# A change to a kernel

A Trainium2 kernel in Tile. Each change is traced through the code before it is run; then its result is given, and at the end why.

## The inputs

From the reference program:

~~~python
D_MODEL = 1024
BATCH = 1
SEQ = 1024
DEPTH = 1
GRID_W = 64
CTX_LEN = 256
N_MOD = 6
EPS = 1e-6
NEG_INF = -1e30
HEAD_DIM = 64
NA_WIDTH = D_MODEL // 2
NA_HEADS = NA_WIDTH // HEAD_DIM
LRU_WIDTH = D_MODEL // 4
LRU_HEADS = 4
LRU_BLOCK = LRU_WIDTH // LRU_HEADS
SC_WIDTH = D_MODEL - NA_WIDTH - LRU_WIDTH
COL_Q = 0
COL_K = COL_Q + NA_WIDTH
COL_V = COL_K + NA_WIDTH
COL_RX = COL_V + NA_WIDTH
COL_RG = COL_RX + LRU_WIDTH
COL_SB = COL_RG + LRU_WIDTH
COL_SC = COL_SB + SC_WIDTH
COL_SX = COL_SC + SC_WIDTH
IN_WIDTH = COL_SX + SC_WIDTH
LRU_CONV = 4
LRU_CONV_LEFT = 2
RG_C = 8.0
SC_CONV = 3
SC_CONV_LEFT = 1
WIN_R = 8
WIN_C = 16
Q_COLS = 16
K_COLS = 32
N_EXPERTS = 16
N_GROUPS = 4
E_PER_GROUP = N_EXPERTS // N_GROUPS
TOP_K = 2
D_EXPERT = 512
kernel_name = 'hybrid_na_rglru_shortconv_moe_dit'
~~~

The reference program's inputs, by name, type and shape:

~~~text
x: float32 [1, 1024, 1024]
c: float32 [1, 1024]
ctx: float32 [1, 256, 1024]
c_ctx: float32 [1024]
w_ada: float32 [1, 1024, 6144]
b_ada: float32 [1, 6144]
norm_mix_g: float32 [1, 1024]
w_in: float32 [1, 1024, 2816]
lru_conv_w: float32 [1, 4, 256]
lru_conv_b: float32 [1, 256]
rg_w: float32 [1, 2, 2, 4, 64, 64]
rg_b: float32 [1, 2, 2, 256]
rg_lam: float32 [1, 2, 256]
na_rpb: float32 [1, 8, 15, 31]
sc_conv_w: float32 [1, 3, 256]
sc_conv_b: float32 [1, 256]
mix_out_g: float32 [1, 1024]
w_out: float32 [1, 1024, 1024]
norm_ffn_g: float32 [1, 1024]
w_router: float32 [1024, 16]
b_router: float32 [16]
w_gate: float32 [1, 16, 1024, 512]
w_up: float32 [1, 16, 1024, 512]
w_down: float32 [1, 16, 512, 1024]
final_g: float32 [1024]
~~~

## The kernel

This version passes the check below. Parts that the changes do not touch are left out, as marked.

~~~python
from contextlib import ExitStack
import numpy as np
import concourse.bass as bass
import concourse.tile as tile
from concourse import mybir
F32 = mybir.dt.float32
F32R = mybir.dt.float32r
I32 = mybir.dt.int32
U32 = mybir.dt.uint32
AF = mybir.ActivationFunctionType
ALU = mybir.AluOpType
AX = mybir.AxisListType
PSUM = bass.MemoryType.PSUM
DRAM = bass.MemoryType.DRAM
P = 128
D = 1024
KD = D // P
T = 1024
C = 256
TA = T + C
TL = T + 2 * P
NE = 16
# ... lines 23 to 35 left out
def rev(ap):
    dims = [list(d) for d in ap.ap]
# ... lines 38 to 46 left out
class Kernel:
    def __init__(self, tc, a, dbg=None):
        self.tc, self.nc, self.a, self.dbg = tc, tc.nc, a, dbg or {}
        self.V, self.S, self.G, self.E = self.nc.vector, self.nc.scalar, self.nc.gpsimd, self.nc.tensor
# ... lines 51 to 55 left out
    def load(self, out, in_, eng=None):
        return (eng or self.nc.sync).dma_start(out=out, in_=in_)
# ... lines 58 to 64 left out
    def rsqrt_mean(self, ms, n):
        self.V.tensor_scalar(ms, ms, 1.0 / n, EPS, op0=ALU.mult, op1=ALU.add)
        self.G.tensor_tensor(out=ms, in0=ms, in1=self.half[:, 0:1].to_broadcast(list(ms.shape)), op=ALU.pow)
    def run(self):
        tc, nc, a, V = self.tc, self.nc, self.a, self.V
        with ExitStack() as es:
            const = es.enter_context(self.pool("const", bufs=1))
            dram = es.enter_context(self.pool("dram", space=DRAM, bufs=1))
            vec = const.tile([P, P], F32, name="vec")
            V.memset(vec, 0.0)
            self.load(vec[0:V_N, :], a["vecs"])
            cst = self.cst = const.tile([P, C_N], F32, name="cst")
            self.load(cst, a["cst"])
            self.vec = vec
# ... lines 79 to 82 left out
            self.vt = const.tile([P, P], F32, name="vt")
# ... lines 84 to 86 left out
            self.over, self.done, self.order, self.cnts = (const.tile([1, n], I32, name=c) for c, n in (
                ("over", NE), ("done", NE), ("order", NE), ("cnts", 7)))
# ... lines 89 to 92 left out
            self.mod_d = dram.tile([4, D], F32, name="mod_d")
            self.acc_d = dram.tile([T + P, D], F32, name="acc_d")
            self.h2_d = dram.tile([T, D], F32, name="h2_d")
            self.list_d = dram.tile([NE * TL, 2], I32, name="list_d")
# ... lines 97 to 117 left out
    def start(self):
        a, V, S, G, E = self.a, self.V, self.S, self.G, self.E
        ident, vt, sil = self.ident, self.vt, self.sil
        self.win, self.ws, self.acc = {}, {}, {}
        with self.pool("xp", side="right") as xp:
# ... lines 123 to 142 left out
            E.transpose(pv[:, 0:P], self.vec, ident)
            V.tensor_copy(vt, pv[:, 0:P])
            sg = self.lc
            S.activation(sg, vt[:, 0:16], AF.Exp, scale=-1.0)
            V.tensor_scalar_add(sg, sg, 1.0)
            V.reciprocal(sg, sg)
            V.tensor_mul(sil, vt[:, 0:16], sg)
# ... lines 150 to 162 left out
            def weigh(j):
# ... lines 164 to 168 left out
                for w, k0 in ((1, KA + KG), (0, 0)):
                    V.tensor_scalar_mul(mc[w], wk(k0), sv(w, k0))
                    for k in range(k0 + 1, KV):
                        V.scalar_tensor_tensor(out=mc[w], in0=wk(k), scalar=sv(w, k), in1=mc[w], op0=ALU.mult, op1=ALU.add)
                for k in range(KA, KA + KG):
                    G.tensor_scalar_mul(mt[0][:, 0], wk(k), sv(1, k))
                    G.tensor_add(out=mc[1], in0=mc[1], in1=mt[0][:, 0])
                for k in range(KA):
                    G.tensor_add(out=mc[1], in0=mc[1], in1=mt[1][:, k])
# ... lines 178 to 187 left out
            def mods(j, pm):
                md = xp.tile([P, 2, 2], F32, name="md", bufs=2)
                V.tensor_tensor(out=md, in0=pm, in1=vt[:, V_BA + j:V_BA + 16:8, None].to_broadcast([P, 2, 2]), op=ALU.add)
                am = xp.tile([P, 2], F32, name="am", bufs=3)
                V.tensor_scalar(am, md[:, 1, :], 1.0, vt[:, V_GM + j:V_GM + j + 1], op0=ALU.add, op1=ALU.mult)
# ... lines 193 to 221 left out
            self.split_w(0, G)
# ... lines 223 to 227 left out
            self.split_w(1, G)
# ... lines 229 to 265 left out
    def steps(self, i, g, k0, k1):
# ... lines 267 to 271 left out
        for k in range(k0, k1):
            r = self.hc[k] if g == 2 else self.h[k][:, :, o:o + n]
            for q, (l, m) in enumerate(((whi, 0), (whi, 1), (wlo, 0))):
                self.E.matmul(ps[:, 0:n], l[:, k, :], r[:, m, :], start=(k == 0 and q == 0), stop=(k == KD - 1 and q == 2))
        return o, n, ps[:, 0:n]
    def lru_consts(self):
        a, V, S, G, vt, lc = self.a, self.V, self.S, self.G, self.vt, self.lc
        z, u, s, q = (lc[:, 4 * i:4 * i + 4] for i in range(4))
        V.tensor_scalar_mul(z, vt[:, V_LAM:V_LAM + 4], -1.0)
        V.scalar_tensor_tensor(out=u, in0=z, scalar=-1.0, in1=z, op0=ALU.mult, op1=ALU.min)
# ... lines 282 to 292 left out
        V.scalar_tensor_tensor(out=q, in0=q, scalar=2.0, in1=z, op0=ALU.mult, op1=ALU.add)
        V.tensor_scalar_mul(lc[:, 0:4], q, 4.0)
        V.tensor_scalar_mul(lc[:, 4:8], q, -4.0)
        V.tensor_scalar_mul(self.hb, vt[:, V_RB:V_RB + 8], 0.5)
        gw = self.gw = self.vp.tile([P, 8, P], F32, name="gw", bufs=1)
        G.memset(gw, 0.0)
# ... lines 299 to 301 left out
    def inproj(self, hc_es):
        a, V, S, G, E = self.a, self.V, self.S, self.G, self.E
        vt, lc, hb, ones, ident = self.vt, self.lc, self.hb, self.ones, self.ident
# ... lines 305 to 310 left out
        def pump(*queues):
            for tasks in queues:
                for t in list(tasks):
                    if next(t, 0) == 0:
# ... lines 315 to 318 left out
        def conv(ch, rx):
            xc = free.pop(0)
            xcs[ch] = xc
            V.tensor_scalar(xc[:, 0:LW], rx[:, 0:LW], vt[:, V_CW + ch:V_CW + ch + 1], vt[:, V_CB + ch:V_CB + ch + 1],
                            op0=ALU.mult, op1=ALU.add)
            for k in range(1, 4):
                w = vt[:, V_CW + 2 * k + ch:V_CW + 2 * k + ch + 1]
                V.scalar_tensor_tensor(out=xc[:, 0:LW], in0=rx[:, k:k + LW], scalar=w, in1=xc[:, 0:LW], op0=ALU.mult, op1=ALU.add)
            free.append(rx)
        def lru(ch, d):
# ... lines 329 to 331 left out
            bufs = [free.pop(0) for _ in range(4)]
# ... lines 333 to 343 left out
            V.scalar_tensor_tensor(out=ti, in0=ti, scalar=1.0, in1=xc[:, 0:n], op0=ALU.add, op1=ALU.mult)
            yield 1
            S.activation(tr, av, AF.Square)
            V.scalar_tensor_tensor(out=th, in0=tr, scalar=1.0, in1=th, op0=ALU.add, op1=ALU.mult)
# ... lines 348 to 351 left out
            V.tensor_tensor_scan(out=r(tr[:, 1026:1282]), data0=r(av[:, 1026:1282]), data1=r(ti[:, 1026:1282]), initial=0.0,
                                 op0=ALU.mult, op1=ALU.add)
            h0 = tr[:, 1026:1027] if d else tr[:, 1281:1282]
            V.tensor_tensor_scan(out=r(th[:, 0:T]), data0=r(av[:, 0:T]), data1=r(ti[:, 0:T]), initial=h0,
                                 op0=ALU.mult, op1=ALU.add)
            yield 1
            if d:
                y = ylru[ch]
                G.tensor_add(out=y[:, 0:T], in0=y[:, 0:T], in1=th[:, 0:T])
# ... lines 361 to 365 left out
        def lrus():
            for _ in range(1):
# ... lines 368 to 371 left out
        def gelu(ch, x):
# ... lines 373 to 377 left out
            V.tensor_scalar(w, w, 0.044715, 1.0, op0=ALU.mult, op1=ALU.add)
            G.tensor_mul(out=w, in0=w, in1=xv)
            yield 1
            S.activation(w, w, AF.Tanh, scale=GELU_C)
            V.scalar_tensor_tensor(out=w, in0=w, scalar=1.0, in1=xv, op0=ALU.add, op1=ALU.mult)
# ... lines 383 to 386 left out
        def norm(ys, base):
            while len(free) < 4 or (base == 0 and not all(gelu_done)):
                yield 1
            sq = [free.pop(0) for _ in ys]
            for ch in range(2):
                S.activation(sq[ch][:, 0:T], ys[ch][:, 0:T], AF.Square)
            G.tensor_add(out=sq[0][:, 0:T], in0=sq[0][:, 0:T], in1=sq[1][:, 0:T])
# ... lines 394 to 399 left out
            V.tensor_scalar(rc, pn, 1.0 / 256, EPS, op0=ALU.mult, op1=ALU.add)
            G.tensor_tensor(out=rc, in0=rc, in1=self.half[:, 0:1].to_broadcast([P, 8]), op=ALU.pow)
            yield 1
            hl = [[sq[ch], free.pop(0)] for ch in range(2)]
            for hh in range(2):
                pr = self.psu.tile([P, 512], F32, name="ps")
                for t in range(4):
                    E.matmul(pr[:, t * P:(t + 1) * P], rc[:, hh * 4 + t:hh * 4 + t + 1].to_broadcast([P, P]), ident,
                             start=True, stop=True)
                for ch in range(2):
                    y = ys[ch][:, hh * 512:hh * 512 + 512]
                    V.scalar_tensor_tensor(out=y, in0=y, scalar=vt[:, V_MG + base + ch:V_MG + base + ch + 1],
# ... lines 412 to 425 left out
        def mod_rows():
# ... lines 427 to 436 left out
            for p in range(4):
                acc = self.mo.tile([P, D], F32, name="macc")
                row = self.mo.tile([1, D], F32, name="mrow")
                self.load(row, a["b_row"][:, (p + 2) * D:(p + 3) * D])
                for k in range(KD):
# ... lines 442 to 445 left out
                    else:
                        V.scalar_tensor_tensor(out=acc, in0=wa, scalar=self.sil[:, k:k + 1], in1=acc, op0=ALU.mult, op1=ALU.add)
# ... lines 448 to 452 left out
                G.tensor_sub(out=lo, in0=acc, in1=hi.bitcast(F32))
                yield 1
                for hh in range(2):
                    cs = slice(hh * 512, hh * 512 + 512)
                    pr = self.psu.tile([P, 512], F32, name="ps")
                    for i, x in enumerate((hi, lo)):
                        E.matmul(pr[0:1, :], one, x[:, cs], start=(i == 0), stop=(i == 1))
                    V.tensor_add(row[:, cs], pr[0:1, :], row[:, cs])
                self.load(self.mod_d[p:p + 1, :], row)
                yield 1
        def bias_table():
            for ty, s in enumerate((15, 7, -1)):
# ... lines 465 to 488 left out
        rxs = [free.pop(0) for _ in range(2)]
# ... lines 490 to 509 left out
        for ch in range(2):
            pb, sx = free.pop(0), free.pop(0)
            p, y = pb, sx
            V.memset(p[:, 0:1], 0.0)
            V.memset(p[:, T + 1:T + 2], 0.0)
            b = 2 + 3 * ch
            block(b, lambda g, o, n, ps: S.copy(sx[:, o:o + n], ps))
            block(b + 1, lambda g, o, n, ps: V.tensor_mul(p[:, 1 + o:1 + o + n], ps, sx[:, o:o + n]))
            V.tensor_scalar(y[:, 0:T], p[:, 0:T], vt[:, V_SW + ch:V_SW + ch + 1], vt[:, V_SB + ch:V_SB + ch + 1],
                            op0=ALU.mult, op1=ALU.add)
            for k in range(1, 3):
                w = vt[:, V_SW + 2 * k + ch:V_SW + 2 * k + ch + 1]
                V.scalar_tensor_tensor(out=y[:, 0:T], in0=p[:, k:k + T], scalar=w, in1=y[:, 0:T], op0=ALU.mult, op1=ALU.add)
            block(b + 2, lambda g, o, n, ps: V.tensor_mul(y[:, o:o + n], ps, y[:, o:o + n]))
            ysc[ch] = y
            free.append(pb)
        gx = [free.pop(0) for _ in range(2)]
        side.append(norm(ysc, 2))
        for ch in range(2):
            x = gx[ch]
            block(8 + ch, lambda g, o, n, ps: S.copy(x[:, o:o + n], ps))
            side.append(gelu(ch, x))
        side.append(norm(ylru, 0))
        def ev_v(ch):
            pend = []
            def transposes():
                o, n, vT = pend.pop()
                pt = self.pst.tile([P, 512], F32, name="pt")
                for i in range(n // P):
                    E.transpose(pt[:, i * P:(i + 1) * P], vT[:, i * P:(i + 1) * P], ident)
                nb = n // P
                vo = vos[0][:, 0:T].bitcast(F32R).rearrange("p (b j d) -> p b j d", j=2, d=64)
                vos.append(vos.pop(0))
                pv = pt[:, 0:n].rearrange("p (b d) -> p b d", d=64)
                S.copy(vo[:, 0:2 * nb, 0, :], pv)
                V.tensor_sub(vo[:, 0:2 * nb, 1, :], pv, vo[:, 0:2 * nb, 0, :].bitcast(F32))
                self.load(self.v_d[o:o + n, 2 * ch:2 * ch + 2].rearrange("(b p) h j d -> p b (h j d)", p=P),
                          vo[:, 0:2 * nb].rearrange("p (b h) j d -> p b (h j d)", h=2).bitcast(F32))
            def ev(g, o, n, ps):
                if pend:
                    transposes()
                vT = self.vp.tile([P, 512], F32, name="vT", bufs=2)
                S.copy(vT[:, 0:n], ps)
                pend.append((o, n, vT))
            return ev, transposes
        flush = None
        vos = [free.pop(0) for _ in range(3)]
        for ch in range(4):
            ev, fl = ev_v(ch)
            def evac(g, o, n, ps):
                nonlocal flush
                if g == 0 and flush:
                    flush()
                    flush = None
                ev(g, o, n, ps)
            block(10 + ch, evac)
            flush = fl
        flush()
# ... lines 568 to 573 stand in the diff
        for ch in range(4):
            def ev(g, o, n, ps):
                for b in range(2):
                    h, r, q = 2 * ch + b, slice(64 * b, 64 * b + 64), slice(64 - 64 * b, 128 - 64 * b)
                    kx = self.kxc[h // 4][:, h % 4] if g == 2 else self.kx[h][:, o:o + n]
                    S.copy(kx[r], ps[r])
                    V.tensor_sub(kx[q], ps[r], kx[r].bitcast(F32))
            block(14 + ch, ev)
        drain(late)
        hc_es.close()
        qp = self.kq_es.enter_context(self.pool("qp", side="right", bufs=1))
        qs = [lambda dt, i=i: qp.tile([P, D], dt, name=f"q{i}") for i in range(16)]
        self.qs = [[qs[8 * j + i](F32R) for i in range(8)] for j in range(2)]
        self.kq = ks[:8] + qs[8:15] + qs[:8] + qs[15:] + ks[8:]
        self.ep = self.ep_es.enter_context(self.pool("ep", side="right", bufs=1))
        self.masks, self.bts = {}, []
        self.bias_tile(self.ep)
        self.mask(0)
        self.bias(0)
        for ch in range(4):
            def ev(g, o, n, ps):
                for b in range(2):
                    qh, ql = (x[2 * ch + b] for x in self.qs)
                    r = slice(64 * b, 64 * b + 64)
                    hv = tiled(qh[r], g)
                    S.copy(hv, grid(ps[r]))
                    V.tensor_sub(tiled(ql[r], g), grid(ps[r]), hv.bitcast(F32))
            block(18 + ch, ev)
            for b in range(2):
                r, q = slice(64 * b, 64 * b + 64), slice(64 - 64 * b, 128 - 64 * b)
                for x in self.qs:
                    x = x[2 * ch + b].bitcast(F32)
                    self.load(x[q], x[r])
    def bias_tile(self, pool):
        bt = pool.tile([P, 2, D], F32, name=f"bt{len(self.bts)}")
        self.G.memset(bt[:, :, 384:640], 0.0)
        self.bts.append(bt)
    def mask(self, n):
        self.masks[n] = self.ep.tile([P, 2, 384], F32, name="mask")
        for g in range(2):
            self.load(self.masks[n][:, g], self.a["mask"][3 * g + TY[n]])
    def bias(self, p):
        n, h, bt = p // 4, 2 * (p % 4), self.bts[p % 2]
        for g in range(2):
            o = (128, 0)[g]
            v = bass.AP(tensor=bt.tensor, offset=bt[:, g, 0:1].offset, ap=[list(bt.ap[0]), [640, 2], [1, 384]])
            self.load(v, self.b_d[h:h + 2, TY[n], :, o:o + 384].rearrange("h p k -> p h k"))
            self.G.tensor_add(out=v, in0=v, in1=self.masks[n][:, g:g + 1].to_broadcast([P, 2, 384]))
    def attention(self):
        a, V, S, G, E = self.a, self.V, self.S, self.G, self.E
        ident = self.ident
        ii = self.cst[:, C_II:C_II + 64]
        self.bp_es, self.ps_es = ExitStack(), ExitStack()
        bp = self.bp_es.enter_context(self.pool("bp", bufs=1))
        self.block = lambda i, dt: bp.tile([P, D], dt, name=f"block{i}")
        self.blocks = [None] * 8
        self.bias_tile(self.ep_es.enter_context(self.pool("ep2", side="right", bufs=1)))
# ... lines 631 to 633 left out
        with self.pool("ap") as ap:
            grow = ap.tile([P, 512], F32, name="grow", bufs=1)
            vc = ap.tile([P, 2, 8, P], F32R, name="vc", bufs=1)
            vws, ys, lss, pys, phs, sms, pts, pvs, yTs = ({} for _ in range(9))
# ... lines 638 to 645 left out
            def scores(u, g):
# ... lines 647 to 658 left out
                V.tensor_tensor_reduce(out=sm, in0=ps[:, all_], in1=self.bts[(u // 2) % 2][:, g, b0:b0 + 640], op0=ALU.add,
# ... lines 660 to 678 left out
            def values(u, part):
# ... lines 680 to 688 left out
                for q, (pp, m, w, b0, b1) in enumerate(jobs):
# ... lines 690 to 695 left out
                    else:
                        x = pp[:, 0, b0]
                        mv = bass.AP(tensor=x.tensor, offset=x.offset, ap=[list(x.ap[0]), [(5 + b1 - b0) * P, 2], [1, P]])
# ... lines 699 to 703 left out
            def back(u):
                n, h = divmod(u, 8)
                if h % 4 == 0:
                    pys[n] = psy.tile([P, 2, 4, 64], F32, name="py")
# ... lines 708 to 711 left out
                if h % 4 == 3:
# ... lines 713 to 715 left out
                    V.tensor_tensor(out=ys[n].rearrange("p g (h d) -> p g h d", d=64)[:, :, hs], in0=pys[n],
                                    in1=ls[:, :, hs, None].to_broadcast([P, 2, 4, 64]), op=ALU.mult)
            nms = {}
            def norm(n, g):
                y = ys[n][:, g]
                self.show("yna", y, 2 * n + g)
                ms = nms[n, g] = ap.tile([P, 1], F32, name="ms")
                S.activation(ap.tile([P, 640], F32, name="sm", bufs=3)[:, 0:512], y, AF.Square, accum_out=ms)
                self.rsqrt_mean(ms, 512)
            def norm2(n, g):
                y = ys[n][:, g]
                V.scalar_tensor_tensor(out=y, in0=y, scalar=nms.pop((n, g)), in1=grow, op0=ALU.mult, op1=ALU.mult)
            def norm3(n, g):
                y = ys[n][:, g]
                yn = self.block(4, F32R) if n == 3 and g else ap.tile([P, D], F32R, name="yn", bufs=1)
                yn = [yn[:, j * 512:j * 512 + 512].rearrange("p (b q) -> p b q", q=P) for j in range(2)]
                pt = pss.tile([P, 1024], F32, name="ps")
                for b in range(4):
                    E.transpose(pt[:, b * P:(b + 1) * P], y[:, b * P:(b + 1) * P], ident)
                yv = [t.rearrange("p b q -> p (b q)") for t in yn]
                self.split(yv[0], yv[1], pt[:, 0:512])
                c = (2 * n + g) * P
                for j in range(2):
                    self.load(self.y_d[j][0:512, c:c + P].rearrange("(b p) q -> p b q", p=P), yn[j].bitcast(F32))
            self.load(vc.bitcast(F32), self.v_d[T:TA].rearrange("(b p) h j d -> p b h (j d)", p=P))
            windows(0)
            self.load(grow, a["mg"][:, 0:512].to_broadcast([P, 512]))
            last = 32
            for g in range(2):
                expo(0, g, scores(0, g))
            for u in range(last + 2):
                n, h = divmod(u, 8)
                if h == 4 and n < 3:
                    self.mask(n + 1)
                    windows(n + 1)
                if h % 2 == 1 and (u + 3) // 2 < 16:
                    self.bias((u + 3) // 2)
                for g in range(2):
                    mx = scores(u + 1, g) if u + 1 < last else None
                    sub = turn(u, g) if u < last else None
                    if mx is not None and g == 0:
                        expo(u + 1, g, mx)
                    if 1 <= u <= last:
                        values(u - 1, g)
                        if g:
                            copy_y(u - 1)
                    if mx is not None and g:
                        expo(u + 1, g, mx)
                    if sub:
                        sub()
                    if g == 0 and u >= 2:
                        back(u - 2)
                    if n > 0:
                        step = {(2, 0): (norm, 0), (2, 1): (norm, 1), (3, 0): (norm2, 0), (3, 1): (norm3, 0),
                                (4, 0): (norm2, 1), (4, 1): (norm3, 1)}.get((h, g))
                        if step:
                            step[0](n - 1, step[1])
                self.wout_step(u)
            for g in range(2):
                norm(3, g)
# ... lines 776 to 792 stand in the diff
                self.load(self.blocks[k], a["w_out"][k * P:(k + 1) * P, :])
        if u >= 26:
            k = u - 26
            hi, lo, raw = self.kq[k](F32R), self.kq[15 + k](F32R), self.blocks[k % 4]
            if k % 2 or k == 6:
                self.split(hi, lo, raw)
            else:
                self.G.tensor_copy(hi, raw)
                self.G.tensor_sub(lo, raw, hi.bitcast(F32))
            if k < 4:
                self.load(raw, a["w_out"][(k + 4) * P:(k + 5) * P, :])
            self.whi.append(hi)
            self.wlo.append(lo)
        if u == 30:
            self.mix_load(0, [self.kq[i] for i in (8, 9, 10)])
        if u == 31:
            self.ep_es.close()
# ... lines 810 to 839 stand in the diff
            sl = slice(it * P, (it + 1) * P)
            if bufs is None:
                bufs = [lambda dt, c=c: self.op.tile([P, D], dt, name=c, bufs=1) for c in ("ys0", "ys1", "xt")] if it % 2 \
                    else self.kq[23:]
            ys, xt = [f(F32R) for f in bufs[:2]], bufs[2](F32)
            ys = [y.rearrange("p (k q) -> p k q", q=P) for y in ys]
            for j in range(2):
                self.load(ys[j].bitcast(F32), self.y_d[j][:, sl].rearrange("(k p) q -> p k q", p=P))
            self.load(xt, natural(self.a["x"], it))
            self.ins[it] = ys, xt
    def wout(self, it, halves=(0, 1), k0=0, k1=KD):
        ys = self.ins[it][0]
        for hh in halves:
            cs = slice(hh * 512, hh * 512 + 512)
            if k0 == 0:
                self.po[hh] = self.ps[0].tile([P, D], F32, name="ps")[:, 0:512]
            for k in range(k0, k1):
                for i, (y, w) in enumerate(((0, self.whi), (0, self.wlo), (1, self.whi))):
                    self.E.matmul(self.po[hh], ys[y][:, k, :], w[k][:, cs],
                                  start=(k == 0 and i == 0), stop=(k == KD - 1 and i == 2))
    def residual(self, it):
        V, G, xt, po, row = self.V, self.G, self.ins[it][1], self.po, self.rows[0]
        x1 = self.x1 = self.kq[11](F32) if it == 0 else self.block(9, F32) if it == 1 else self.op.tile([P, D], F32, name="x1")
        for hh in range(2):
            cs = slice(hh * 512, hh * 512 + 512)
            V.tensor_tensor(out=x1[:, cs], in0=po[hh], in1=row[:, cs], op=ALU.mult)
            yield
            V.tensor_add(out=x1[:, cs], in0=x1[:, cs], in1=xt[:, cs])
            if hh:
                self.show("x1", x1, slice(it * P, (it + 1) * P))
            yield
    def mixout(self):
        tc, nc, a, V, S, G, E = self.tc, self.nc, self.a, self.V, self.S, self.G, self.E
        cst, ident, ones, rows = self.cst, self.ident, self.ones, self.rows
        list_d = self.list_d
        pss, psv, psy = self.ps
        op = self.op = self.op_es.enter_context(self.pool("op2", side="right"))
        bp = self.bp_es.enter_context(self.pool("bp2", bufs=1))
        first8 = self.block
        self.block = lambda i, dt: bp.tile([P, D], dt, name=f"block{i}") if i > 7 else first8(i, dt)
        self.blocks[4:] = [self.block(i, F32) for i in range(4, 11)]
        self.raws = self.blocks[:9]
        self.los, self.his = [], []
        osum = op.tile([P, NE], F32, name="osum", bufs=4)
        V.memset(osum, 0.0)
        state = dict(osum=osum)
        scat = []
        first = Weights(self, 0)
        self.queue, self.ws = [first], [first]
        pc = psv.tile([P, NE], F32, name="pv")
        E.matmul(pc, ones, self.sws, start=True, stop=True)
        V.tensor_add(self.br, self.br, pc)
        x1s, xTs, h2s, mss, routed, hots = {0: self.x1}, {}, {}, {}, {}, {}
        def norm(it, residual=()):
            h2 = h2s[it] = op.tile([P, D], F32, name="h2")
            ms = op.tile([P, 2], F32, name="ms", bufs=3)
            for hh in range(2):
                cs = slice(hh * 512, hh * 512 + 512)
                if residual:
                    for _ in range(2):
                        next(residual)
# ... lines 901 to 909 left out
            for hh in range(2):
                cs = slice(hh * 512, hh * 512 + 512)
                V.scalar_tensor_tensor(out=h2[:, cs], in0=x1[:, cs], scalar=ms, in1=rows[2][:, cs], op0=ALU.mult, op1=ALU.mult)
                yield
                (V if it == 7 else G).tensor_add(out=h2[:, cs], in0=h2[:, cs], in1=rows[1][:, cs])
                yield
        def after(n, task):
            for _ in range(n):
                yield
            yield from task
        def together(*tasks):
            tasks = list(tasks)
            while tasks:
                for t in list(tasks):
                    if next(t, 0) == 0:
                        tasks.remove(t)
# ... lines 926 to 932 left out
        def logits(xT):
            pl = psv.tile([P, NE], F32, name="pv")
            for k in range(KD):
                E.matmul(pl, xT[:, k, :], self.wr[:, k, :], start=(k == 0), stop=(k == KD - 1))
            return pl
        def route(it, pl):
            q = op.tile([P, 12, NE], F32, name="q", bufs=3)
# ... lines 940 to 948 left out
            V.tensor_tensor_reduce(out=lg, in0=lg, in1=self.br, op0=ALU.add, op1=ALU.min, scale=-1.0, scalar=3.0e38, accum_out=c[:, 0:1])
# ... lines 950 to 957 left out
            for i, a0, a1 in ((0, pg[:, :, 0::2], pg[:, :, 1::2]), (2, pg[:, :, 0:2], pg[:, :, 2:4]), (4, pg[:, :, 0:2], rev(pg[:, :, 2:4]))):
                V.tensor_tensor(out=s6[:, :, i:i + 2], in0=a0, in1=a1, op=ALU.add)
                yield
            V.tensor_reduce(out=sc[:, 0:4], in_=s6, axis=AX.X, op=ALU.max)
# ... lines 962 to 966 left out
            V.tensor_scalar(t1, cst[:, C_GRP:C_GRP + 16], ix[:, 0, 0:1], -0.5, op0=ALU.is_equal, op1=ALU.add)
# ... lines 968 to 974 left out
            for j, oh in enumerate((oh1, oh2)):
                V.tensor_scalar(oh, cst[:, C_I16:C_I16 + 16], ix[:, 1, j:j + 1], None, op0=ALU.is_equal)
                yield
            V.tensor_tensor(out=oo, in0=oh1, in1=oh2, op=ALU.add)
            yield
            on = op.tile([P, NE], F32, name="osum", bufs=4)
            V.tensor_tensor(out=on, in0=state["osum"], in1=oo, op=ALU.add)
            yield
            V.tensor_tensor(out=c[:, 7:8], in0=w8[:, 0:1], in1=w8[:, 1:2], op=ALU.add)
# ... lines 984 to 986 left out
            rec = op.tile([P, 2, 2], I32, name="rec", bufs=3)
            V.tensor_copy(rec[:, :, 0], self.tok[:, it:it + 1].to_broadcast([P, 2]))
# ... lines 989 to 992 left out
            state["osum"] = on
        def rank(it):
            q, c, rec, before = routed.pop(it)
            oo, rk = q[:, 6, :], q[:, 7, :]
            pk = psy.tile([P, NE], F32, name="py")
            E.matmul(pk, cst[:, C_TRI:C_TRI + P], oo, start=True, stop=False)
            E.matmul(pk, ones, before, start=False, stop=True)
            for _ in range(8):
                yield
            V.tensor_tensor(out=rk, in0=pk, in1=cst[:, C_E:C_E + 16], op=ALU.add)
            yield
            if it >= 6:
                hot = hots[it] = op.tile([P, P], F32, name="hot")
                V.tensor_scalar(hot, self.slot, rk[:, 0:1], oo[:, 0:1], op0=ALU.is_equal, op1=ALU.mult)
                yield
            for j in range(2):
                oh = q[:, 4 + j, :]
                V.tensor_tensor_reduce(out=oh, in0=oh, in1=rk, op0=ALU.mult, op1=ALU.add, scale=1.0, scalar=0.0, accum_out=c[:, 8 + j:9 + j])
                yield
                si = op.tile([P, 1], I32, name=f"si{j}")
                G.tensor_copy(si, c[:, 8 + j:9 + j])
                st = nc.gpsimd.indirect_dma_start(
                    out=list_d, out_offset=bass.IndirectOffsetOnAxis(ap=si[:, 0:1], axis=0),
                    in_=rec[:, j, :], in_offset=None)
                for x in scat:
                    tc.declare_no_dep(st.ins, x.ins, reason="slots are unique")
                scat.append(st)
        together(norm(0))
        self.mix_load(2)
        for it in range(1, 8):
            if it == 3:
                self.los, self.his = ([self.kq[i](F32R) for i in c] for c in ((8, 9, 10), (11, 12, 13)))
                self.xgs = [self.block(9, F32), self.blocks[10], self.kq[14](F32)]
                for x in self.xgs:
                    G.memset(x, 0.0)
            if it > 1:
                self.load(natural(self.acc_d[0:T], it - 1), self.x1)
            self.load(natural(self.h2_d, it - 1), h2s[it - 1])
            self.fetches(1)
            if it == 1:
                xTs[0] = op.tile([P, KD, P], F32, name="xT")
            self.wout(it, (0,), 0, 5)
            turn(x1s.pop(it - 1), xTs[it - 1], (0, 1) if it == 1 else (1,))
            self.wout(it, (0,), 5)
            own = norm(it, self.residual(it))
            for _ in range(2):
                next(own)
            xT = xTs[it] = op.tile([P, KD, P], F32, name="xT")
            together(route(it - 1, logits(xTs.pop(it - 1))))
            if it < 7:
                self.wout(it, (1,), 0, 4)
                next(own)
                turn(x1s[it], xT, (0,))
                self.wout(it, (1,), 4)
                together(own, rank(it - 1))
                self.mix_load(it + 2)
                if it > 3:
# ... lines 1050 to 1081 stand in the diff
                E.matmul(xp[:, k * P:(k + 1) * P], x[:, k * P:(k + 1) * P], m,
                         start=(first and k % 4 == 0), stop=(last and k % 4 == 3))
        pick(self.xgs[0], ident, True)
        pick(h2s[6], hots[6])
        together(route(7, pl))
        self.load(natural(self.acc_d[0:T], 7), self.x1)
        self.load(natural(self.h2_d, 7), h2s[7])
        r7 = rank(7)
# ... lines 1090 to 1097 stand in the diff
        V.tensor_copy(cn, pc[0:1, :])
        V.tensor_copy(self.cnts[:, 0:2], cn[:, 0:2])
        self.show("cnt", cn)
        self.op_es.close()
        self.show("list", list_d.bitcast(F32))
        self.show("h2", self.h2_d)
    def fetches(self, n=99, eng=None):
        while n and self.queue and self.raws:
            w = self.queue[0]
            raw = self.raws.pop(0)
            self.load(raw, self.a["w_moe"][w.e, w.next], eng)
            w.raw.append(raw)
            w.next += 1
            n -= 1
            if w.next == 12:
                self.queue.pop(0)
    def places(self, buf):
        V, cst, cn, N = self.V, self.cst, self.cn, NE - 2
        dn, key, rk = (buf[0:1, 16 * i:16 * i + n] for i, n in enumerate((NE, N, N)))
        g1, g2 = (buf[0:1, i:i + N * N].rearrange("o (p e) -> o p e", e=N) for i in (256, 512))
        fix = lambda c: cst[0:1, c:c + N]
        inner, outer = (lambda x: x[:, None, :].to_broadcast([1, N, N])), (lambda x: x[:, :, None].to_broadcast([1, N, N]))
        V.scalar_tensor_tensor(out=key, in0=cn[:, 2:], scalar=16.0, in1=fix(C_TIE), op0=ALU.mult, op1=ALU.add)
        V.tensor_tensor(out=g1, in0=inner(key), in1=outer(key), op=ALU.is_gt)
        V.tensor_reduce(out=rk, in_=g1, axis=AX.X, op=ALU.add)
        V.tensor_tensor(out=g1, in0=inner(rk), in1=outer(fix(C_POS)), op=ALU.is_equal)
        for dst, x, c in ((self.order[:, 2:], fix(C_I16 + 2), 0), (self.cnts[:, 2:6], cn[:, 2:], ASK - 2)):
            V.tensor_tensor(out=g2, in0=g1, in1=inner(x), op=ALU.mult)
            V.tensor_reduce(out=key, in_=g2, axis=AX.X, op=ALU.add)
            V.tensor_copy(dst, key[:, c:c + dst.shape[1]])
        V.tensor_tensor(out=g2, in0=g1, in1=outer(fix(C_CAP)), op=ALU.mult)
        V.tensor_reduce(out=key, in_=g2.rearrange("o p e -> o e p"), axis=AX.X, op=ALU.add)
        V.memset(dn, 2.0 * P)
        V.tensor_copy(dn[:, 2:], key)
        V.tensor_copy(self.done, dn)
        V.scalar_tensor_tensor(out=dn, in0=dn, scalar=-1.0, in1=cn, op0=ALU.mult, op1=ALU.add)
        V.tensor_scalar_max(dn, dn, 0.0)
        V.tensor_copy(self.over, dn)
        V.tensor_reduce(out=rk[:, 0:1], in_=dn, axis=AX.X, op=ALU.max)
        V.tensor_copy(self.cnts[:, 6:], rk[:, 0:1])
    def gather(self, rec, xg, m=P, src=None):
        self.nc.gpsimd.indirect_dma_start(
            out=xg[0:m], out_offset=None, in_=self.h2_d if src is None else src,
            in_offset=bass.IndirectOffsetOnAxis(ap=rec[0:m, 0:1], axis=0), bounds_check=T - 1, oob_is_err=False)
    def experts(self):
        tc, nc, a, V, S, G, E = self.tc, self.nc, self.a, self.V, self.S, self.G, self.E
        ident, acc_d, list_d = self.ident, self.acc_d, self.list_d
        gather = self.gather
        with self.pool("me", side="right", bufs=1) as me, ExitStack() as pes:
            xgs = self.xgs
            x00 = me.tile([P, KD, P], F32R, name="xT00")
            row5 = me.tile([P, D], F32, name="row5")
            x1x = [me.tile([P, KD, P], F32R, name="xT10"), me.tile([P, KD, P], F32R, name="xT11")]
            x01 = me.tile([P, KD, P], F32R, name="xT01")
            xTs = [[x00, x01], x1x]
            recs = me.tile([P, NE, 2, 2], I32, name="recs")
            HALF = P // 2
# ... lines 1155 to 1167 left out
            ws[0].preps(12)
# ... lines 1169 to 1172 left out
            def scatter(rec, y, m=P):
                nc.gpsimd.indirect_dma_start(
                    out=acc_d, out_offset=bass.IndirectOffsetOnAxis(ap=rec[0:m, 0:1], axis=0),
                    in_=y[0:m], in_offset=None, compute_op=ALU.add)
# ... lines 1177 to 1193 left out
            def silu(t, g, u):
                S.activation(t, g, AF.Tanh, scale=0.5)
                V.scalar_tensor_tensor(out=t, in0=t, scalar=1.0, in1=g, op0=ALU.add, op1=ALU.mult)
                V.tensor_mul(t, t, u)
            class Tile:
# ... lines 1199 to 1201 left out
                def gate_up(self, half, k0=0, k1=KD):
                    if k0 == 0:
                        self.pg[half] = psg.tile([P, 512], F32, name=f"{self.name}{half}")
                    for k in range(k0, k1):
                        for i, (x, m) in enumerate(TERMS):
# ... lines 1207 to 1218 left out
                def down(self, c, half):
                    if half == 0 and c == 0:
                        self.py = [psy.tile([P, 512], F32, name="py") for _ in range(2)]
                    for f in (2 * half, 2 * half + 1):
                        for i, (x, m) in enumerate(TERMS):
# ... lines 1224 to 1231 left out
            class Half(Tile):
                def pair(self, ps, x, hi, lo, first, last):
                    E.matmul(ps[0:HALF] if not first else ps, x[:, 0:HALF] if not first else x, lo if not first else hi,
                             start=first, stop=False)
                    E.matmul(ps if not first else ps[0:HALF], x if not first else x[:, 0:HALF], hi if not first else lo,
# ... lines 1237 to 1259 left out
                def down(self, c, half):
                    if half == 0 and c == 0:
                        self.py = [psy.tile([P, 512], F32, name="py") for _ in range(2)]
# ... lines 1263 to 1286 left out
            lv = list_d.rearrange("(e j p) c -> e p j c", p=P, j=TL // P)
            expert = {0: 0, 1: 1}
            def look(i):
                if i < NE:
                    if i >= 2:
                        expert[i] = nc.values_load(self.order[0:1, i:i + 1], engines=(mybir.EngineType.SP,),
                                                   min_val=0, max_val=NE - 1)
# ... lines 1294 to 1296 left out
            def second(i):
                return xgs[1 + i % 2]
            def rows(i):
                return HALF if KINDS[i] == "H" or KINDS[i] == "I" and (i == 1 or i > 1 and RANKS[i - 2] < 7) else 0
            def ahead(i):
                if rows(i):
                    gather(rec(i, 1), second(i), rows(i))
            def later(i, n, w):
                with tc.If(n <= P + HALF) as small:
                    if not rows(i):
                        gather(rec(i, 1), second(i), HALF)
                        turn_half(second(i))
                    run(Half(rec(i, 1), None, w, "ph"))
                with small.Else():
                    gather(rec(i, 1), second(i))
                    run(Tile(rec(i, 1), turn(second(i), 1), w, "ph"))
            def overflow():
                w2 = xgs[2], yt
                xT, hT = xgs[1].rearrange("p (k t) -> p k t", t=P), ut.rearrange("p (k t) -> p k t", t=P)
                with tc.For_i(0, NE) as e:
                    n = nc.values_load(self.over[0:1, bass.ds(e, 1)], min_val=0, max_val=T - P)
                    with tc.If(n > 0):
                        o = nc.values_load(self.done[0:1, bass.ds(e, 1)], min_val=P, max_val=2 * P)
                        with tc.For_i(0, n, P) as j:
                            r = me.tile([P, 2], I32, name="rec")
                            self.load(r, list_d[bass.ds(e * TL + o + j, P), :])
                            gather(r, xgs[0])
                            for hh in range(2):
                                pt = pst.tile([P, 512], F32, name="pt")
                                for i in range(4):
                                    E.transpose(pt[:, i * P:(i + 1) * P], xgs[0][:, (hh * 4 + i) * P:(hh * 4 + i + 1) * P], ident)
# ... lines 1328 to 1341 left out
                            py = [psy.tile([P, 512], F32, name="py") for _ in range(2)]
# ... lines 1343 to 1347 left out
                            for c in range(2):
                                cs = slice(c * 512, c * 512 + 512)
                                V.scalar_tensor_tensor(out=xgs[0][:, cs], in0=py[c], scalar=r[:, 1:2].bitcast(F32),
                                                       in1=row5[:, cs], op0=ALU.mult, op1=ALU.mult)
                            scatter(r, xgs[0])
            look(0)
            look(1)
            self.load(row5, self.mod_d[3:4, :].to_broadcast([P, D]), S)
            gather(rec(1, 0), xgs[0])
# ... lines 1357 to 1369 left out
            for i in range(NE - 1):
# ... lines 1371 to 1400 left out
                if i:
                    x0 = turn(xgs[0], 0)
                    gather(rec(i + 2, 0), xgs[0]) if i + 2 < NE else None
# ... lines 1404 to 1423 left out
                else:
# ... lines 1425 to 1430 left out
                    if i and rows(i + 1):
                        turn_half(second(i + 1))
                    if not i:
                        x0 = turn(xgs[0], 0)
                        gather(rec(i + 2, 0), xgs[0])
# ... lines 1436 to 1442 left out
            w = ws[NE - 1]
# ... lines 1444 to 1447 left out
            i, accs = NE - 1, []
            scr, ms = ut, self.sil[:, 0:12]
            def acc(m):
                for _ in range(m):
# ... lines 1452 to 1475 left out
            def put(t, x):
                nc.gpsimd.indirect_dma_start(
                    out=out, out_offset=bass.IndirectOffsetOnAxis(ap=t.rec[:, 0:1], axis=0),
                    in_=x, in_offset=None, bounds_check=T - 1, oob_is_err=False)
            gather(rec(i, 1), second(i))
            t = Tile(rec(i, 0), x0, w, "pg")
            w.preps(12)
            fg = self.raws.pop(0)
            self.load(fg, a["final_g"].to_broadcast([P, D]))
# ... lines 1485 to 1489 left out
            gather(rec(i, 0), xgs[0], P, acc_d)
# ... lines 1491 to 1494 left out
            gather(rec(i, 1), xgs[1], P, acc_d)
# ... lines 1496 to 1505 left out
            last(t, xgs[0], 0, 8)
            last(t, xgs[0], 1, 8)
# ... lines 1508 to 1518 left out
            last(s, xgs[1], 0, 10)
# ... lines 1520 to 1522 left out
            put(t, xgs[0])
            last(s, xgs[1], 1, 10)
            put(s, xgs[1])
class Weights:
    def __init__(self, k, e):
        self.k, self.e, self.raw, self.parts, self.next, self.freed = k, e, [], [], 0, 0
# ... lines 1529 to 1536 left out
    def preps(self, n, eng=None):
        while len(self.parts) < n:
            self.split(eng)
# ... lines 1540 to 1551 left out
def _layout(i):
# ... lines 1553 to 1569 left out
    tok = np.arange(T, dtype=np.int32).reshape(2, 8, 4, 16).transpose(1, 3, 2, 0).reshape(P, 8)
    linit = np.zeros((NE * TL, 2), np.int32)
    linit[:, 0] = T + np.arange(NE * TL) % P
# ... lines 1573 to 1577 left out
    for g in range(2):
        for ty, n in enumerate((0, 1, 3)):
            ok = row_ok[8 * g:8 * g + 8, None, 4 * g:4 * g + 12, None] & col_ok[None, 16 * n:16 * n + 16, None, KS[n]:KS[n] + 32]
            mask[g, ty] = np.where(ok, 0.0, NEG)
    w_gu = np.concatenate([f["w_gate"][0], f["w_up"][0]], axis=2).reshape(NE, 8, P, D)
    w_moe = np.concatenate([w_gu, f["w_down"][0].reshape(NE, 4, P, D)], axis=1)
    return {
        "x": f["x"][0], "ctx": f["ctx"][0], "vecs": vecs, "w_ada": f["w_ada"][0], "b_row": f["b_ada"], "w_in": f["w_in"][0],
        "rg_w": f["rg_w"][0], "rpb": rpb, "mask": mask.reshape(6, P, 384), "w_out": f["w_out"][0],
        "mg": f["mix_out_g"], "gf": f["norm_ffn_g"], "w_router": f["w_router"], "b_router": f["b_router"].reshape(1, NE),
        "w_moe": w_moe, "final_g": f["final_g"].reshape(1, D),
        "cst": cst, "tok": tok, "linit": linit, "slot": np.arange(P, dtype=np.float32)[None],
    }
def kernel(**inputs):
# ... lines 1592 to 1599 left out
    for i, (shape, dtype) in enumerate(_OUTS):
# ... lines 1601 to 1606 left out
~~~

## The check

Each version is built for the chip and then run in the instruction-level simulator with its race detector on. The run must end, and the outputs must be finite and agree with the reference within bounds. A version can fail by a data race, a semaphore race, a deadlock, NaN or inf, wrong values, a read of memory that it has not written, or a refusal by the build. The simulator fills memory that was never written with NaN and refuses most reads of bytes that still belong to an earlier tile. Tile gives a tile its slot at its first write; tiles of one tag take their slots in the order in which the code first writes them, while other ready work may be reordered; a deadlock over slots is found when the kernel is built. The race detector takes semaphore waits and drains, with what follows from them, as order. Queue order serves between TensorE's matmuls and transposes, except in the row-tile case below; on another engine it does not order a compute instruction's write after an earlier compute instruction's read, whatever the distance. It also counts as data races, when nothing orders them, two engines on one PSUM bank and 32-partition quadrant, reads included; two matmuls from different row tiles of one tiling mode into one bank and quadrant; and two Pool instructions in which different Q7 cores both read or both write the same 16 partitions, the cores being counted from each operand's start partition. A wait on an engine's compute instruction covers its earlier compute instructions. Most reads of SBUF or PSUM bytes last written under another tensor's name are refused, padding included.

## Change 1, to the kernel above

~~~diff
--- before.py
+++ after.py
@@ -568,6 +568,9 @@
         drain(side)
         gp_es.close()
         kp = self.kq_es.enter_context(self.pool("kp", side="right", bufs=1))
+        self.wr = self.vec.rearrange("p (k e) -> p k e", e=NE)
+        self.cols = vt[:, 0:24].rearrange("p (j k) -> p j k", j=3)
+        self.br, self.sws, self.tok = vt[:, 24:40], vt[:, 40:56], vt[:, 56:64].bitcast(I32)
         ks = [lambda dt, i=i: kp.tile([P, D], dt, name=f"k{i}") for i in range(10)]
         self.kx = [ks[i](F32R) for i in range(8)]
         self.kxc = [ks[8 + i](F32R).rearrange("p (h c) -> p h c", c=C) for i in range(2)]
@@ -776,17 +779,24 @@
             self.wout(0)
             for g in range(2):
                 norm2(3, g)
+            for g in range(2):
+                norm3(3, g)
             for _ in self.residual(0):
                 pass
             self.load(natural(self.acc_d[0:T], 0), self.x1)
-            for g in range(2):
-                norm3(3, g)
+            V.scalar_tensor_tensor(out=self.rows[2], in0=self.rows[2], scalar=1.0, in1=self.gf, op0=ALU.add, op1=ALU.mult)
     def wout_step(self, u):
         a = self.a
         if u == 16:
             self.load(self.acc_d[T:T + P, :], a["x"][0:P, :])
             self.load(natural(self.h2_d, 7), natural(a["x"], 7))
             self.whi, self.wlo, self.ins, self.po = [], [], {}, {}
+            self.load(self.wr, a["w_router"].rearrange("(k p) e -> p k e", p=P))
+            self.load(self.br, a["b_router"].to_broadcast([P, NE]))
+            for j, row in enumerate((self.mod_d[1], self.mod_d[2], a["gf"][0])):
+                self.load(self.cols[:, j], row.rearrange("(k p) -> p k", p=P))
+            self.load(self.tok, a["tok"])
+            self.load(self.list_d, a["linit"])
         if u == 25:
             self.blocks[:4] = [self.block(i, F32) for i in range(4)]
             for k in range(4):
@@ -810,30 +820,19 @@
             self.op_es = ExitStack()
             op = self.op = self.op_es.enter_context(self.pool("op", side="right", bufs=1))
             self.rows = [op.tile([P, D], F32, name=f"row{r}") for r in range(3)]
-            self.wr = op.tile([P, KD, NE], F32, name="wr")
-            self.br = op.tile([P, NE], F32, name="br")
-            self.tok = op.tile([P, 8], I32, name="tok")
             self.gf = self.kq[11](F32)
             for r, t in enumerate(self.rows):
                 self.load(t, self.mod_d[r:r + 1, :].to_broadcast([P, D]))
             self.load(self.gf, a["gf"].to_broadcast([P, D]))
             self.mix_load(1, [self.kq[i] for i in (12, 13, 14)])
-            self.load(self.wr, a["w_router"].rearrange("(k p) e -> p k e", p=P))
-            self.load(self.br, a["b_router"].to_broadcast([P, NE]))
-            cols = self.cols = op.tile([P, 3, KD], F32, name="cols")
-            for j, row in enumerate((self.mod_d[1], self.mod_d[2], a["gf"][0])):
-                self.load(cols[:, j], row.rearrange("(k p) -> p k", p=P))
-            self.load(self.tok, a["tok"])
             self.slot = op.tile([P, P], F32, name="slot")
             self.load(self.slot, a["slot"].to_broadcast([P, P]))
-            self.load(self.list_d, a["linit"])
-        if u == 33:
+        if u == 24:
             V, cols, wr = self.V, self.cols, self.wr
-            V.scalar_tensor_tensor(out=self.rows[2], in0=self.rows[2], scalar=1.0, in1=self.gf, op0=ALU.add, op1=ALU.mult)
             V.scalar_tensor_tensor(out=cols[:, 1], in0=cols[:, 1], scalar=1.0, in1=cols[:, 2], op0=ALU.add, op1=ALU.mult)
-            sw, self.sws = (self.op.tile(list(n), F32, name=c) for c, n in (("sw", (P, KD, NE)), ("sws", (P, NE))))
-            V.tensor_tensor(out=sw, in0=wr, in1=cols[:, 0, :, None].to_broadcast([P, KD, NE]), op=ALU.mult)
-            V.tensor_reduce(out=self.sws, in_=sw.rearrange("p k e -> p e k"), axis=AX.X, op=ALU.add)
+            V.tensor_scalar_mul(self.sws, wr[:, 0, :], cols[:, 0, 0:1])
+            for k in range(1, KD):
+                V.scalar_tensor_tensor(out=self.sws, in0=wr[:, k, :], scalar=cols[:, 0, k:k + 1], in1=self.sws, op0=ALU.mult, op1=ALU.add)
             V.tensor_tensor(out=wr, in0=wr, in1=cols[:, 1, :, None].to_broadcast([P, KD, NE]), op=ALU.mult)
     def mix_load(self, it, bufs=None):
         if it < 8:
@@ -1050,32 +1049,26 @@
                     first.preps(it - 3)
         early = op.tile([P, 2], I32, name="early", bufs=1)
         self.load(early, list_d[0:P])
-        self.gather(early, self.xgs[0])
         self.queue.append(Weights(self, 1))
         self.ws.append(self.queue[-1])
         for k in range(0, KD, 2):
             self.wout(it, (1,), k, k + 2)
             self.his += self.whi[k:k + 2]
             self.los += self.wlo[k:k + 2]
-            if k == 0:
-                first.preps(4, V)
             if k == 2:
                 next(own)
                 turn(x1s[7], xT, (0,))
-                first.preps(5, V)
         r6 = rank(6)
         next(r6)
-        for _ in range(3):
+        for _ in range(5):
             next(own)
         turn(x1s[7], xT, (1,))
+        self.gather(early, self.xgs[0])
+        first.preps(4, V)
         pl = logits(xT)
         for _ in range(10):
             next(r6)
-        next(own)
-        next(own)
-        first.preps(7, G)
         together(own)
-        together(r6)
         xp = self.xp = pss.tile([P, D], F32, name="ps")
         def pick(x, m, first=False, last=False):
             for k in range(KD):
@@ -1090,8 +1083,8 @@
         for _ in range(11):
             next(r7)
         pick(h2s[7], hots[7], False, True)
-        together(r7)
-        first.preps(10, V)
+        together(r6, r7)
+        first.preps(7, V)
         pc = psy.tile([P, NE], F32, name="py")
         E.matmul(pc, ones, state["osum"], start=True, stop=True)
         cn = self.cn = self.lc[0:1, 0:NE]
~~~

### Trace

1. Diff, hunk by hunk.
- Hunk 1: `self.wr` becomes a view of `vec`. `cols`, `br`, `sws` and `tok` become views of `vt` columns 0:24, 24:40, 40:56 and 56:64.
- Hunk 2: `norm3(3, g)` goes before `residual(0)`, and the `rows[2]` product goes after the `acc_d` store. At `u == 16` the loads of `wr`, `br`, `cols`, `tok` and `list_d` are added.
- Hunk 3: five tiles (`wr`, `br`, `tok`, `cols`, `sw`/`sws`) leave the `op` pool. The `u == 33` block becomes `u == 24`, with `sws` as an eight-step chain.
- Hunk 4: the early gather, the `preps` calls and the `next(own)` calls move, and `together(r6)` is deferred.
- Hunk 5: `together(r6, r7)`, and `preps(10, V)` becomes `preps(7, V)`.

2. Shapes of the views. `vec` is `[P, P]` F32 and 8*16 = 128, so `"p (k e) -> p k e"` with e=16 gives `[P, 8, 16]`, which is the old `wr`. 3*8 = 24 gives `cols` as `[P, 3, 8]`. 24+16 = 40, 40+16 = 56 and 56+8 = 64 are disjoint and inside 128. `bitcast(I32)` keeps 4 bytes, so the `tok` DMA does not cast and may stay on sync. Views of one tile keep that tile's name, so the rule about another tensor's name is not met.

3. Do old readers of `vec` or `vt` come after the overwrite? `vec` is read by `E.transpose(pv[:, 0:P], self.vec, ident)` in `start`. `vt` is read in `start`, `lru_consts`, `conv`, the shortconv and `norm` of `inproj`. All of these are traced before `drain(late)`, hence before attention at u = 16. The printed attention lines read `grow`, `ii` and `bts`, not `vt`. Tile's access history orders the new DMAs after those reads. Hidden lines of attention and of `experts` could read `vt`, but no printed one does.

4. Is the source of `cols` written by u = 16? `self.load(self.mod_d[p:p + 1, :], row)` is in `mod_rows`, whose placement is in left-out lines. The previous version reads the rows at a later point, but bias and mod tasks are side work of `inproj`, and `drain(late)` precedes attention. The dependency follows the DRAM tile. `a["gf"][0]` is an input.

5. Arithmetic at u = 24. First `cols[:, 1] = (1 + cols1) * cols2`. Then k = 0 writes `sws = wr[:,0] * cols[:,0,0]`, k = 1 adds `wr[:,1] * cols[:,0,1]`, and k = 7 is last. `wr` is scaled only afterwards. This is the old sum. Scalars are `[P, 1]` fp32 in SBUF, and every operand starts at partition 0. Each step reads the `sws` just written on the same engine; Vector issue order alone would not make that safe, but Tile puts a semaphore there. The loads at u = 16 come before the reads.

6. `list_d` is initialised at u = 16. Its readers and scatterers are all in `mixout`: `early` and the `indirect_dma_start` in `rank`. `declare_no_dep` covers scatter against scatter only, so the init still orders ahead of them.

7. Does the moved `rows[2]` product close a cycle over a slot? `kq = ks[:8] + qs[8:15] + ...`, so `kq[11]` is q11 in pool `qp`, bufs=1. `self.gf = self.kq[11](F32)` takes it, and `residual(0)` does `x1 = self.kq[11](F32)`, the same tag. Before the change `gf` had its last read at u = 33, ahead of `x1`. Now the first write of `x1` is traced before `in1=self.gf`. That write must wait for the release of `gf`, hence for the later-traced product. The product needs `rows[2]` and `gf`, both loaded by DMA at the op-pool step. It needs neither `x1`, `po` nor `acc_d`. The order constraint binds only first writes within a tag, and the product is ready work that writes an already placed tile. It can be emitted before the `x1` multiply, so there is no cycle.

8. PSUM slots in the same stretch. `wout(0)` holds two `ps` tiles of two banks each as `po`. `norm3` takes two more. With only two slots, the first transpose waits for `po[0]`, whose reader is `V.tensor_tensor(out=x1[:, cs], in0=po[hh], ...)`. That reader waits for q11, that is for the product of step 7, which waits for loads only. The chain ends. The second `norm3` tile then follows a release of `po[1]` or of the first tile. `block(4, F32R)` and `yn` have no consumer in `residual`. The bufs count is left out, and the argument holds with two.

9. `y_d` columns written by `norm3(3, g)` are 6*128 and 7*128. They are read by `mix_load` of 6 and 7 at the ends of trips 4 and 5, later in the code.

10. `own` counts. Old: 2 in the loop, 1 at k == 2, 3, then 2, making 8. New: 2, 1, 5, also 8, then `together(own)`. Exhaustion is no closer. `turn(x1s[7], xT, (1,))` now comes after more of `own`, so x1's second half is at least as complete, and `logits` still follows it.

11. `r6` counts. The first `next` reaches yield 1 and ten more reach yield 11. Eight waiting yields, then `rk` (yield 9), `hot` (yield 10) and the j = 0 reduction (yield 11). `hots[6]` therefore exists for `pick(h2s[6], hots[6])`. The scatters and the j = 1 reduction now run in `together(r6, r7)`. `q` and `rec` have bufs=3, so items 6 and 7 coexist. `before` of item 6 is already consumed by the matmul, with osum bufs=4. `si0` and `si1` each go copy, then scatter, per item, so one slot would also serve.

12. Early gather. `early` is loaded before either scatter of items 6 and 7 in code, so those scatters wait for that load. The gather reads `h2_d` with stores 0 to 6 traced, and `h2_d` 7 is stored afterwards. Unfilled entries are at least 1024, so `bounds_check=T - 1` skips them and `xgs[0]` keeps its `memset` zeros. `pick(self.xgs[0], ident, True)` still follows the gather. The result is the same.

13. `preps`. Three parts are made in trips 4 to 6, then 4, then 7, and `ws[0].preps(12)` completes them. `his` and `los` hold 3+8 = 11, enough for 7. Nine raws plus seven freed give 16 fetches, at least 12. The body of `split` and lines 1155 to 1167 are left out, so whether all twelve raws are fetched at that call stays unseen.

14. Weighing. No printed line gives a certain fault. The riskiest new access is the late read of `gf` behind the `x1` that reuses q11. The product's own inputs, `rows[2]` and `gf`, close it, since neither depends on `x1`. The remaining doubt is a deadlock over that slot, then a hidden `vt` reader, then the `preps` count. The forecast is a pass.

Verdict before the run: it passes the check (chance of passing: 71 in 100).

### Result

The version deadlocked.

~~~text
DeadlockException: Deadlock detected!
Tile q11_5121 (needed by I-5122, InstTensorTensor from kernel.py::864) is waiting for a slot of tag 'q11' (without tag= or offset=, a tile's tag is its name) of pool 'qp' (bufs=1); all of that tag's slots are held by q11_4997.
If the tiles on a line above must be live at the same time, raise bufs= for their tag or give some of them another tag.
  line 1596, in kernel: with tile.TileContext(nc) as tc:
~~~

## Trying a fix

The message says that q11_5121, first written by I-5122, an InstTensorTensor, waits for the one slot of tag q11 in pool qp, held by q11_4997. Both come from `self.kq[11](F32)`: q11_4997 is `self.gf`, and q11_5121 is the `x1` of `residual(0)`, whose first write is the multiply by `row`. The last reader of `gf` is the `rows[2]` product. Change 1 moved it from the `u == 33` step to after `residual(0)`, so the older tile is released only by a Vector instruction traced behind the Vector write that needs the slot. Step 7 saw this chain but trusted reordering to break it; the build shows it did not. A repair can put the last use of `gf` before that write. Raising `bufs` would cost space; directly before `residual(0)` keeps the move past `norm3`.

~~~diff
--- before.py
+++ after.py
@@ -782,8 +782,8 @@
             for g in range(2):
                 norm3(3, g)
+            V.scalar_tensor_tensor(out=self.rows[2], in0=self.rows[2], scalar=1.0, in1=self.gf, op0=ALU.add, op1=ALU.mult)
             for _ in self.residual(0):
                 pass
             self.load(natural(self.acc_d[0:T], 0), self.x1)
-            V.scalar_tensor_tensor(out=self.rows[2], in0=self.rows[2], scalar=1.0, in1=self.gf, op0=ALU.add, op1=ALU.mult)
     def wout_step(self, u):
         a = self.a
~~~

The product needs only the loads of `rows[2]` and `gf`, so `gf` is released before `x1` is first written, and no value changes. No tile or count is added. The message lists no waiting `ps` tile, which speaks against a stall of `norm3`. A second fault may still hide behind the build's refusal: a left-out reader of `vt` or `vec`, or the raws left for `ws[0].preps(12)`. These doubts weigh less than the evidence for the slot. Chance of passing: 77 in 100.

The patched version passed the check.

The run confirms that the slot over q11 was the fault and that no other one stops this version; the patched version was not run on a chip. The patch cures the fault for the check. It gives up only the product's place behind `residual(0)`. Both `norm3` calls stay in front, as the change set out. Moving the last use of `gf` was not the only possible repair: the message also names a larger `bufs=` or another tag. No other printed place needs the same mending.

## Why change 1 failed

The deciding rule is that a tile takes its slot at its first write, and that a held slot is free only after the holder's last use. Where all slots of a tag are held, that last use has to be scheduled before the next tile's first write. Code order that puts it first secures this; independence in data alone does not. Before the change the product in the `u == 33` block ran ahead of `residual(0)` in the code, which kept the rule. Likely the scheduler did not take the product past the blocked multiply; the message does not show that step.

On a chip. The build stops while the instructions are being ordered, so no program exists and nothing reaches a chip.

The trace in hindsight. Step 7 found the right pair and even saw that the last read had moved behind the first write. It then took the general permission to reorder ready work as a promise that the scheduler would do so here.

The printed order was enough to raise the alarm: `for _ in self.residual(0)` stands before the product with `in1=self.gf`, and step 7 itself notes `bufs=1`. The product's loaded inputs show only that no data edge leads back to `x1`; they do not show that the slot is freed in time.

Step 8 inherited the error, since its chain for two `ps` slots was declared ended by step 7. The patched version passes with both `norm3` calls ahead of `residual(0)`, so that order was not a fault of its own. The number of `ps` slots is in left-out lines, so the pass does not show whether `norm3` had to wait for `po`. Step 14 named this slot as the riskiest access and closed it with the same argument, though it kept it as the first remaining doubt. Apart from the fault, step 1 miscounts: six tiles leave the `op` pool, since `sw` and `sws` are two. Step 6 is wrong to place all readers of `list_d` in `mixout`: `overflow` in `experts` loads from it too, by `self.load(r, list_d[bass.ds(e * TL + o + j, P), :])`. That read comes later still, so the order of the init holds.

To carry over. When a change moves the last use of a tile, check whether the slot that it holds is needed by another tile of its tag whose first write now stands earlier in the code. Do not count on the scheduler hoisting that use past the write merely because its data are ready.
